# A change to a kernel

A Trainium2 kernel in raw Bass. Each change is traced through the code before it is run; then its result is given, and at the end why.

## The inputs

From the reference program:

~~~python
D_MODEL = 1024
BATCH = 1
SEQ = 512
DEPTH = 2
N_A_LAYERS = DEPTH // 2
N_B_LAYERS = DEPTH - N_A_LAYERS
CONV_WIDTH = 3
N_HEADS = 16
HEAD_DIM = D_MODEL // N_HEADS
N_KV_HEADS = 4
GQA_GROUP = N_HEADS // N_KV_HEADS
CMP_BLOCK = 32
CMP_STRIDE = 16
CMP_HIDDEN = 4 * HEAD_DIM
SEL_BLOCK = 64
SEL_TOP = 16
WINDOW = 512
Q_BLOCK = 128
N_EXPERTS = 16
N_GROUPS = 4
EXPERTS_PER_GROUP = N_EXPERTS // N_GROUPS
TOP_K = 2
D_FF_EXPERT = D_MODEL // 2
ALPHA = (2 * DEPTH) ** 0.25
BETA = (8 * DEPTH) ** -0.25
LN_EPS = 1e-5
NEG = -1e30
FORCE = 1e9
kernel_name = "hybrid_shortconv_nsa_yoco_moe"
_drawn_inputs = setup_inputs
def setup_inputs(seed: int = 0) -> dict:
    key = jax.random.key(seed)
    ks = jax.random.split(key, 24)
    f32 = jnp.float32
    D = D_MODEL
    nrm = lambda k, shape, s: jax.random.normal(k, shape, f32) * s
    gate_pattern = jnp.repeat(jnp.array([0.0, 0.0, 1.0, 0.0, 0.0, 1.0], f32), D)
    return {
        "x": nrm(ks[0], (BATCH, SEQ, D), 1.0),
        "c": nrm(ks[1], (BATCH, D), 1.0),
        "ada_w": nrm(ks[2], (DEPTH, D, 6 * D), 0.1 * D ** -0.5),
        "ada_b": gate_pattern[None, :] + nrm(ks[3], (DEPTH, 6 * D), 0.02),
        "ln_g": 1.0 + nrm(ks[4], (DEPTH, 2, D), 0.02),
        "ln_b": nrm(ks[5], (DEPTH, 2, D), 0.02),
        "conv_w_in": nrm(ks[6], (N_A_LAYERS, D, 3 * D), D ** -0.5),
        "conv_w": nrm(ks[7], (N_A_LAYERS, CONV_WIDTH, D), CONV_WIDTH ** -0.5),
        "conv_b": nrm(ks[8], (N_A_LAYERS, D), 0.02),
        "conv_w_out": nrm(ks[9], (N_A_LAYERS, D, D), BETA * D ** -0.5),
        "w_kv": nrm(ks[10], (D, 6 * N_KV_HEADS * HEAD_DIM), D ** -0.5),
        "cmp_pe": nrm(ks[11], (2, CMP_BLOCK, HEAD_DIM), 0.02),
        "cmp_w1": nrm(ks[12], (2, CMP_BLOCK * HEAD_DIM, CMP_HIDDEN), (CMP_BLOCK * HEAD_DIM) ** -0.5),
        "cmp_b1": nrm(ks[13], (2, CMP_HIDDEN), 0.02),
        "cmp_w2": nrm(ks[14], (2, CMP_HIDDEN, HEAD_DIM), CMP_HIDDEN ** -0.5),
        "cmp_b2": nrm(ks[15], (2, HEAD_DIM), 0.02),
        "w_qg": nrm(ks[16], (N_B_LAYERS, D, N_HEADS * HEAD_DIM + 3 * N_HEADS), D ** -0.5),
        "b_g": nrm(ks[17], (N_B_LAYERS, 3 * N_HEADS), 0.02),
        "w_o": nrm(ks[18], (N_B_LAYERS, N_HEADS * HEAD_DIM, D), BETA * (N_HEADS * HEAD_DIM) ** -0.5),
        "router_w": nrm(ks[19], (D, N_EXPERTS), D ** -0.5),
        "router_bias": nrm(ks[20], (N_EXPERTS,), 0.01),
        "w_gu": nrm(ks[21], (DEPTH, N_EXPERTS, D, 2 * D_FF_EXPERT), D ** -0.5),
        "w_down": nrm(ks[22], (DEPTH, N_EXPERTS, D_FF_EXPERT, D), BETA * D_FF_EXPERT ** -0.5),
    }
def setup_inputs(seed=0):
    import zlib
    import numpy as np
    out = dict(_drawn_inputs(seed))
    spreads = {}
    factors = {'cmp_pe': 13.681, 'cmp_b1': 5.288, 'cmp_b2': 4.704, 'b_g': 26.675}
    for name, (base, spread) in spreads.items():
        noise = np.random.default_rng([zlib.crc32(name.encode()), seed]).standard_normal(out[name].shape)
        drawn = base * np.exp(spread * noise) if base else spread * noise
        out[name] = __import__('jax').numpy.asarray(drawn.astype(out[name].dtype))
    for name, factor in factors.items():
        out[name] = (out[name] * factor).astype(out[name].dtype)
    return out
~~~

## The kernel

This version passes the check below. Parts that the changes do not touch are left out, as marked.

~~~python
from contextlib import ExitStack
import concourse.bass as bass
from concourse import mybir
F32 = mybir.dt.float32
F32R = mybir.dt.float32r
BF16 = mybir.dt.bfloat16
U32 = mybir.dt.uint32
ALU = mybir.AluOpType
ACT = mybir.ActivationFunctionType
AX_X = mybir.AxisListType.X
P = 128
BANK = 512
D = 1024
SEQ = 512
DEPTH = 2
KD = D // P
TT = SEQ // P
NH, HD, NKV = 16, 64, 4
GQA = NH // NKV
NCMP, CMP_STRIDE, CMP_BLOCK = 31, 16, 32
NE, NG, EPG, FF = 16, 4, 4, 512
# ... lines 22 to 26 left out
NSPLIT = 3
# ... lines 28 to 33 left out
def hybrid_trunk(nc, x, c, ada_w, ada_b, ln_g, ln_b, conv_w_in, conv_w, conv_b, conv_w_out,
# ... lines 35 to 53 left out
    B_O = B_Q + len(qw)
# ... lines 55 to 58 left out
    with ExitStack() as ctx:
# ... lines 60 to 64 left out
        def at(name, shape, dt, offset):
            return nc.alloc_sbuf_tensor_at(name, shape, dt, offset=offset)
# ... lines 67 to 73 left out
        class Count:
            pool = {}
            def __init__(self, name, total=0):
                if name not in Count.pool:
                    Count.pool[name] = [sem(name), 0]
                self.sem, self.base = Count.pool[name]
                Count.pool[name][1] += total
            def at(self, value):
                return self.sem, self.base + value
# ... lines 83 to 87 left out
        KB = 1024
        X0 = region(16416)
        U0 = region(32 * KB)
        V0 = region(32 * KB)
        S0 = region(40 * KB + 128)
        A0 = region(12 * KB)
        rows = at("rows", [P, 3, D], F32, A0)
        ident = new("ident", [P, P], F32)
        identb = new("identb", [P, P], BF16)
        ones_col = new("ones_col", [P, 1], F32)
        eps_col = new("eps_col", [P, 1], F32)
        fold = new("fold", [P, NE], F32)
# ... lines 100 to 104 left out
        ln_mv = new("ln_mv", [P, TT, 8], F32)
# ... lines 106 to 111 left out
        acol = new("acol", [P, KD], F32)
        bcol = new("bcol", [P, KD], F32)
        rbias = new("rbias", [P, NE], F32)
        xt = at("xt", [P, TT, D], F32, X0)
# ... lines 116 to 119 left out
        u_t = at("u_t", [P, KD, SEQ], F32, U0 + 16 * KB)
# ... lines 121 to 128 left out
        us = at("us", [P, 2, D], F32, S0 + 32 * KB)
        arow = at("arow", [P, D], F32, U0)
        brow = at("brow", [P, D], F32, U0 + 4 * KB)
# ... lines 132 to 136 left out
        bank = [ctx.enter_context(nc.psum_tensor(f"bank{i}", [P, BANK], F32)) for i in range(8)]
# ... lines 138 to 147 left out
        dve_step = sem("dve_step")
# ... lines 149 to 163 left out
        def row(key):
            return rows[:, row_slot(key), :]
        def wait_row(eng, key):
            eng.wait_ge(row_in[row_slot(key)], 16 * (row_count(key) + 1))
        def row_free(eng, *keys):
            for key in keys:
                eng.sem_inc(row_used[row_slot(key)], 1)
# ... lines 171 to 174 left out
        def split_hi(act, b):
            act.wait_ge(raw_in[b % NRAW], 16 * (b // NRAW + 1))
            if b >= NSPLIT:
                act.wait_ge(blk_used, b - NSPLIT + 1)
            nc.scalar.activation(w_hi[:, b % NSPLIT, :], raw[:, b % NRAW, :], ACT.Copy).then_inc(hi_done, 1)
        def split_lo(dve, b):
            dve.wait_ge(hi_done, b + 1)
            s = b % NRAW
            nc.vector.tensor_tensor(w_lo[:, s, :], raw[:, s, :], w_hi[:, b % NSPLIT, :].bitcast(F32),
                                    ALU.subtract).then_inc(lo_done, 1)
# ... lines 185 to 188 left out
        def link(eng, count, step, ins):
            ins.then_inc(step, 1)
            count[0] += 1
            eng.wait_ge(step, count[0])
        dve_n = [0]
# ... lines 194 to 346 left out
        def row_load(pool, key):
# ... lines 348 to 356 left out
            pool.dma_start(row(key), src.partition_broadcast(P)).then_inc(row_in[row_slot(key)], 16)
# ... lines 358 to 388 left out
        def mod_rows(act, s, j, banks):
# ... lines 390 to 394 left out
            for h in range(2):
                nc.scalar.activation(dst[:, h * BANK:(h + 1) * BANK], banks[h][0:1, :],
                                     ACT.Copy).then_inc(s.row_made.sem, 1)
        class Turn:
            def __init__(self, ready=None, banks=(4, 5, 6, 7), split=True):
                self.banks = banks
                self.ready = ready or Count("turn_ready", TT)
                self.turned = Count("turn_turned", 2 * TT)
                self.hi, self.lo = Count("turn_hi", 2 * TT), Count("turn_lo", 2 * TT * split)
        def turn_pe(pe, s, src, i):
            pe.wait_ge(*s.ready.at(i + 1))
            for h in range(2):
# ... lines 407 to 409 left out
                for q in range(4):
                    t = nc.tensor.transpose(bank[s.banks[n % 4]][:, q * P:(q + 1) * P],
                                            src[:, (4 * h + q) * P:(4 * h + q + 1) * P], ident[:])
                t.then_inc(s.turned.sem, 1)
        def turn_act(act, s, dst_hi, i):
            for h in range(2):
                n = 2 * i + h
                act.wait_ge(*s.turned.at(n + 1))
                nc.scalar.activation(dst_hi[:, 4 * h:4 * h + 4, i * P:(i + 1) * P],
# ... lines 419 to 425 stand in the diff
                    pe.wait_ge(*s.hi.at(n - 3))
                for q in range(4):
                    t = nc.tensor.transpose(bank[s.banks[n % 4]][:, q * P:(q + 1) * P],
                                            src[:, (4 * h + q) * P:(4 * h + q + 1) * P], ident[:])
                t.then_inc(s.turned.sem, 1)
        def turn_pe_cols(pe, s, i):
            pe.wait_ge(*s.ready.at(i + 1))
# ... lines 433 to 440 left out
        def turn_act_cols(act, s, g, b, i):
            t = slice(i * P, (i + 1) * P)
            for h in range(2):
                n = 2 * i + h
                act.wait_ge(*s.turned.at(n + 1))
                for q in range(4):
                    k = 4 * h + q
                    m = nc.scalar.activation(u_t[:, k, t], bank[s.banks[n % 4]][:, q * P:(q + 1) * P], ACT.Identity,
                                             bias=b[:, k:k + 1], scale=g[:, k:k + 1])
                m.then_inc(x_full, 1)
            for h in range(2):
                act.wait_ge(x_full, 2 * i + h + 1)
                nc.scalar.activation(u_hi[:, 4 * h:4 * h + 4, t], u_t[:, 4 * h:4 * h + 4, t], ACT.Copy).then_inc(s.hi.sem, 1)
        def turn_dve_cols(dve, s, i):
            t = slice(i * P, (i + 1) * P)
            for h in range(2):
                part = (slice(None), slice(4 * h, 4 * h + 4), t)
                dve.wait_ge(*s.hi.at(2 * i + h + 1))
                nc.vector.tensor_tensor(u_lo[part], u_t[part], u_hi[part].bitcast(F32), ALU.subtract).then_inc(s.lo.sem, 1)
        def turn_dve(dve, s, dst_hi, dst_lo, i):
            for h in range(2):
                n = 2 * i + h
                dve.wait_ge(*s.hi.at(n + 1))
                part = (slice(None), slice(4 * h, 4 * h + 4), slice(i * P, (i + 1) * P))
                nc.vector.tensor_tensor(dst_lo[part], bank[s.banks[n % 4]][:].rearrange("p (k t) -> p k t", k=4),
                                        dst_hi[part].bitcast(F32), ALU.subtract).then_inc(s.lo.sem, 1)
        def modulate(dve, s, l, sc, sh, i):
# ... lines 468 to 473 left out
            m = nc.vector.scalar_tensor_tensor(out=u, in0=row(("mod", l, sc)), scalar=1.0, in1=xt[:, i, :],
                                               op0=ALU.add, op1=ALU.mult)
            link(dve, dve_n, dve_step, m)
            m = nc.vector.tensor_tensor(u, u, row(("mod", l, sh)), ALU.add).then_inc(s.ready.sem, 1)
            if i == TT - 1:
                dve.wait_ge(*s.ready.at(TT))
                row_free(dve, ("mod", l, sc), ("mod", l, sh))
# ... lines 481 to 488 stand in the diff
                b.then_inc(dve_step, 1)
                dve_n[0] += 1
            dve.wait_ge(dve_step, dve_n[0])
            nc.vector.bn_aggr(ln_mv[:, i, 0:2], ln_stat[:, i, :].rearrange("p (a b) -> p a b", b=6)
                              ).then_inc(s.stat.sem, 1)
        def norm_root(act, s, i):
# ... lines 495 to 500 stand in the diff
            nc.vector.tensor_scalar(ln_mv[:, i, 4:5], ln_mv[:, i, 0:1], ln_mv[:, i, 3:4], -1.0, ALU.mult,
                                    ALU.mult).then_inc(s.coef.sem, 1)
        def norm_apply(act, s, i):
            act.wait_ge(*s.coef.at(i + 1))
            nc.scalar.activation(xt[:, i, :], xt[:, i, :], ACT.Identity, bias=ln_mv[:, i, 4:5],
                                 scale=ln_mv[:, i, 3:4]).then_inc(s.norm.sem, 1)
        def norm_rows_pool(pool, s, turn):
            wait_row(pool, ("g", s.l, s.w))
            wait_row(pool, ("b", s.l, s.w))
            pool.wait_ge(*turn.lo.at(2 * TT))
            for i in range(TT):
                nc.gpsimd.tensor_tensor(xt[:, i, :], xt[:, i, :], row(("g", s.l, s.w)), ALU.mult).then_inc(s.gain.sem, 1)
                pool.wait_ge(*s.gain.at(i + 1))
                nc.gpsimd.tensor_tensor(xt[:, i, :], xt[:, i, :], row(("b", s.l, s.w)), ALU.add).then_inc(s.done.sem, 1)
            row_free(pool, ("g", s.l, s.w))
            row_load(pool, ("mod", 1, SC1))
            pool.wait_ge(*s.done.at(TT))
            row_free(pool, ("b", s.l, s.w))
            row_load(pool, ("mod", 1, SH1))
        def norm_last_dve(dve, s, i):
# ... lines 521 to 523 left out
            dve.wait_ge(*s.stat.at(i + 1))
            nc.vector.scalar_tensor_tensor(out=xt[:, i, :], in0=xt[:, i, :], scalar=ln_mv[:, i, 0:1],
                                           in1=row(("g", s.l, s.w)), op0=ALU.subtract, op1=ALU.mult).then_inc(s.gain.sem, 1)
            dve.wait_ge(*s.root.at(i + 1))
            nc.vector.reciprocal(ln_mv[:, i, 3:4], ln_mv[:, i, 2:3]).then_inc(s.coef.sem, 1)
            dve.wait_ge(*s.gain.at(i + 1))
            dve.wait_ge(*s.coef.at(i + 1))
            nc.vector.scalar_tensor_tensor(out=xt[:, i, :], in0=xt[:, i, :], scalar=ln_mv[:, i, 3:4],
# ... lines 532 to 539 stand in the diff
                self.b0, self.mm, self.res = b0, Count("proj_mm", 2 * (TT - 1)), Count("proj_gated", 2 * TT)
        def proj_pe(pe, s, b0, free, between):
            for n in range(2):
                for kh in range(2):
                    b = b0 + 2 * n + kh
# ... lines 545 to 549 left out
                    if n == 1 and kh == 0:
                        cols_pe(pe, moes[0])
                    for i in range(TT):
                        if n == 0 and kh == 1 and i == 0:
# ... lines 554 to 559 stand in the diff
                            m = mm3(bank[s.banks[4 * n + i]][:], v_hi[:, k, t], v_lo[:, k, t], wh[:, kk, :], wl[:, kk, :],
                                    start=(k == 0), stop=(k == KD - 1))
                        if kh == 1 and i < TT - 1:
# ... lines 563 to 566 left out
        def proj_residual(dve, s, ln, n, i):
            if n == 0 and i == 0:
                wait_row(dve, ln.gate)
            if i < TT - 1:
                dve.wait_ge(*s.mm.at((TT - 1) * n + i + 1))
            else:
                dve.wait_ge(blk_used, s.b0 + 2 * n + 2)
# ... lines 574 to 578 left out
            nc.vector.scalar_tensor_tensor(out=xt[:, i, h], in0=xt[:, i, h], scalar=ALPHA, in1=y,
                                           op0=ALU.mult, op1=ALU.add).then_inc(s.res.sem, 1)
        conv_c, conv_z, conv_t, conv_v, conv_hi, conv_lo = (sem("conv_" + n) for n in ("c", "z", "t", "v", "hi", "lo"))
# ... lines 582 to 633 left out
        def conv_act(act):
            for b in range(N_CIN):
# ... lines 636 to 640 left out
                if kh == 1:
                    if part == 0:
                        for m in range(4):
# ... lines 644 to 648 left out
                            nc.scalar.activation(ct[:, m, :], conv_bank(g, m)[:], ACT.Copy).then_inc(conv_c, 1)
                    if part == 1:
                        for m in range(4):
                            q = 4 * half + m
                            act.wait_ge(conv_z, q + 1)
                            nc.scalar.activation(ct[:, m, :], z[:, m, 2:2 + SEQ], ACT.Identity,
                                                 bias=small[:, C_CB + q:C_CB + q + 1],
                                                 scale=small[:, C_CW + 16 + q:C_CW + 17 + q]).then_inc(conv_t, 1)
                    if part == 2:
                        for m in range(4):
                            q = 4 * half + m
                            act.wait_ge(conv_v, q + 1)
                            nc.scalar.activation(v_hi[:, q, :], ct[:, m, :], ACT.Copy).then_inc(conv_hi, 1)
# ... lines 662 to 665 left out
        def v_lo_dve(dve, half):
            for m in range(4):
                q = 4 * half + m
                dve.wait_ge(conv_hi, q + 1)
                nc.vector.tensor_tensor(v_lo[:, q, :], ct[:, m, :], v_hi[:, q, :].bitcast(F32),
                                        ALU.subtract).then_inc(conv_lo, 1)
        def conv_dve(dve):
            for b in range(N_CIN):
# ... lines 674 to 691 left out
                if kh == 1 and part == 1:
                    for tap in (1, 0):
                        for m in range(4):
# ... lines 695 to 701 left out
                            t.then_inc(dve_step, 1)
                            dve_n[0] += 1
                        dve.wait_ge(dve_step, dve_n[0])
                if kh == 1 and part == 2 and not half:
                    v_lo_dve(dve, half)
            ada_macs(dve, ada_a, sum(MACS), 6 * KD - sum(MACS))
# ... lines 708 to 725 stand in the diff
            dve.wait_ge(*s.logit.at(1))
            nc.vector.tensor_copy(mod_cols[:].rearrange("p i k -> p (i k)"), bank[s.proj_banks[7]][:, 0:6 * KD]
                                  ).then_inc(s.pre.sem, 1)
            dve.wait_ge(*s.pre.at(1))
            dve.wait_ge(*s.pre_in.at(16 * 10))
            sc, sh, g, b = (mod_cols[:, i, :] for i in range(4))
            link(dve, dve_n, dve_step, nc.vector.scalar_tensor_tensor(out=acol[:], in0=sc, scalar=1.0, in1=g,
                                                                      op0=ALU.add, op1=ALU.mult))
            link(dve, dve_n, dve_step, nc.vector.scalar_tensor_tensor(out=bcol[:], in0=sc, scalar=1.0, in1=b,
                                                                      op0=ALU.add, op1=ALU.mult))
            nc.vector.tensor_tensor(bcol[:], bcol[:], sh, ALU.add).then_inc(s.pre.sem, 1)
# ... lines 737 to 745 stand in the diff
            nc.vector.scalar_tensor_tensor(out=arow[:], in0=us[:, 1, :], scalar=1.0, in1=row(("g", l, 0)),
                                           op0=ALU.add, op1=ALU.mult).then_inc(s.pre.sem, 1)
            link(dve, dve_n, dve_step, nc.vector.scalar_tensor_tensor(
                out=us[:, 0, :], in0=us[:, 1, :], scalar=1.0, in1=row(("b", l, 0)), op0=ALU.add, op1=ALU.mult))
            dve.wait_ge(*s.pre.at(4))
            nc.vector.tensor_tensor(brow[:], us[:, 0, :], brow[:], ALU.add).then_inc(s.pre.sem, 1)
            dve.wait_ge(x_back, 16 * TT * times)
            split_lo(dve, b0 + 1 + NSPLIT)
# ... lines 754 to 769 stand in the diff
            row_load(pool, ("g", l, 0))
            row_load(pool, ("b", l, 0))
            mod_stored(pool, mod_order.index((l, SC2)))
            pool.dma_start(us[:, 1, :], scratch["mods"][mod_order.index((l, SC2)), :].partition_broadcast(P)
                           ).then_inc(s.pre_in.sem, 16)
        def front_pool(pool, s):
            l = s.l
            mod_stored(pool, mod_order.index((l, SH2)))
            pool.dma_start(brow[:], scratch["mods"][mod_order.index((l, SH2)), :].partition_broadcast(P)
                           ).then_inc(s.pre_in.sem, 16)
            for i, src in enumerate((scratch["mods"][mod_order.index((l, SC2)), :],
                                     scratch["mods"][mod_order.index((l, SH2)), :], ln_g[l, 0], ln_b[l, 0],
                                     ln_g[l, 1], ln_b[l, 1])):
# ... lines 783 to 802 stand in the diff
        sg = at("sg", [P, FF], F32, V0 + 8 * KB)
        hh = at("hh", [P, FF], F32, V0 + 10 * KB)
        ye = at("ye", [P, 2, D], F32, V0 + 12 * KB)
        xe_hi = at("xe_hi", [P, 2, KD, P], F32R, S0)
        xe_lo = at("xe_lo", [P, 2, KD, P], F32R, S0 + 8 * KB)
        ht_hi = at("ht_hi", [P, 4, P], F32R, S0 + 16 * KB)
# ... lines 809 to 815 left out
        def rnew(name, shape, dt=F32):
# ... lines 817 to 821 left out
            assert rat[0] <= S0 + 30 * KB
            return at(name, shape, dt, here)
# ... lines 824 to 830 stand in the diff
        tmp = rnew("tmp", [P, TT, NE])
        oh1 = rnew("oh1", [P, TT, NE])
# ... lines 833 to 838 left out
        col = rnew("col", [P, 8, TT])
# ... lines 840 to 847 left out
        longest_u = rnew("longest_u", [P, 1], U32)
        class Moe:
# ... lines 850 to 860 stand in the diff
                each = {n: Count("moe_" + n, NE + (n == "oh_made")) for n in (
                    "oh_made", "tok_mm", "tok_made", "xg_turned", "xe_hi_made", "xe_lo_made", "sg_made", "h_made",
# ... lines 863 to 865 left out
                self.gated, self.res = Count("moe_gated", TT), Count("moe_res", TT)
                self.turn = (turn_moe0, turn_moe1)[l]
                self.u_out = [Count(f"moe_u_out{i}", 32) for i in range(2)]
                self.xg_in = [Count(f"moe_xg_in{i}", 8 * NE) for i in range(2)]
                self.y_out = [Count(f"moe_y_out{i}", 16 * (PAIRS - i)) for i in range(2)]
                self.yg_in = [Count(f"moe_yg_in{i}", 32) for i in range(TT)]
        moes = [Moe(l) for l in range(DEPTH)]
# ... lines 873 to 882 stand in the diff
                if k % 4 == 0:
                    pe.wait_ge(*s.turn.hi.at(2 * i + k // 4 + 1))
                q = k % 4
                m = nc.tensor.matmul(bank[s.proj_banks[5 + i % 2]][32 * q:32 * (q + 1), 0:P], rws[:, k, :], u_t[:, k, t],
                                     start=(k < 4), stop=(k >= 4), skip_group_check=True)
# ... lines 888 to 904 stand in the diff
            pe.wait_ge(*s.pre_in.at(16 * 10))
# ... lines 906 to 929 stand in the diff
            go(V.tensor_tensor(aff[:], aff[:], bc(col[:, 1, :], full, 2), ALU.mult))
            go(V.tensor_tensor(bia[:], aff[:], bc(rbias[:], full, 1), ALU.add))
            b4 = bia[:].rearrange("p i (g e) -> p (i g) e", e=EPG)
# ... lines 933 to 950 left out
            V.tensor_tensor(chosen[:], oh1[:], oh2[:], ALU.add).then_inc(s.chose.sem, 1)
# ... lines 952 to 958 left out
            dve.wait_ge(*s.posd.at(1))
            go(V.tensor_copy(pos[:], bank[5][:, 0:TT * NE].rearrange("p (i e) -> p i e", e=NE)))
            go(V.tensor_scalar(tmp[:], chosen[:], -4096.0, 4096.0, ALU.mult, ALU.add))
            V.tensor_tensor(posm[:, 0:NE, :].rearrange("p e i -> p i e"), tmp[:], pos[:], ALU.add).then_inc(s.listed.sem, 1)
        def places_dve(dve, s):
            def go(ins):
                link(dve, dve_n, dve_step, ins)
            V = nc.vector
            full = [P, TT, NE]
            for k, oh in enumerate((oh1, oh2)):
                dve.wait_ge(*s.listed.at(1))
# ... lines 970 to 974 left out
            V.tensor_reduce(longest[:], bank[5][:, TT * NE:(TT + 1) * NE], AX_X, ALU.max).then_inc(s.listed.sem, 1)
            dve.wait_ge(*s.listed.at(2))
            V.tensor_copy(longest_u[:], longest[:]).then_inc(s.listed.sem, 1)
        def pass_rows(dve):
            def go(ins):
                link(dve, dve_n, dve_step, ins)
# ... lines 981 to 991 left out
        def places_pe(pe, s):
            pe.wait_ge(*s.chose.at(1))
# ... lines 994 to 1043 left out
        def rows_dve(dve, s, pair, p):
            dve.wait_ge(*s.xe_hi_made.at(2 * pair + p + 1))
            for h in range(2):
                m = nc.vector.tensor_tensor(xe_lo[:, p, 4 * h:4 * h + 4, :],
                                            bank[6 + h][:].rearrange("p (k t) -> p k t", k=4),
                                            xe_hi[:, p, 4 * h:4 * h + 4, :].bitcast(F32), ALU.subtract)
            m.then_inc(s.xe_lo_made.sem, 1)
# ... lines 1051 to 1060 left out
        def step_load(sp, s, pair, p, first=0, last=False):
# ... lines 1062 to 1269 left out
        def over_dve(dve, s):
            o, n = overs[s.l], [0]
            def go(ins):
                link(dve, n, o.step, ins)
            V = nc.vector
            with if_over(dve, s):
                dve.wait_ge(blk_used, s.b0 + EBLK * NE)
# ... lines 1277 to 1296 left out
                wait_row(dve, s.ln.gate)
                dve.wait_ge(*s.ln0.done.at(TT))
                for i in range(TT):
                    go(V.tensor_tensor(over_y[:, i, :], over_y[:, i, :], row(s.ln.gate), ALU.mult))
                    go(V.scalar_tensor_tensor(out=xt[:, i, :], in0=over_y[:, i, :], scalar=1.0 / ALPHA,
                                              in1=xt[:, i, :], op0=ALU.mult, op1=ALU.add))
        def moe_sp(sp, s, next_blocks):
            load_part(sp, s, 0, 0, -2, w_gu, 0, 0)
            load_part(sp, s, 0, 0, -1, w_gu, 0, 1)
            load_part(sp, s, 0, 0, 0, w_gu, 0, 2)
            load_part(sp, s, 0, 0, 1, w_gu, 0, 3)
# ... lines 1308 to 1314 stand in the diff
            with sp.Fori(1, PAIRS - 1) as pair:
                step_load(sp, s, pair, 0)
                step_load(sp, s, pair, 1)
# ... lines 1318 to 1322 left out
        def moe_pool(pool, s):
            for p in range(2):
                pool.wait_ge(*s.u_out[p].at(32))
            for e in range(NE):
                gather(pool, s, e // 2, e % 2)
                if e == 2:
                    row_load(pool, ("mod", s.l, G2))
                    pool.wait_ge(*s.ln0.done.at(TT))
# ... lines 1331 to 1335 left out
            pool.wait_ge(*s.listed.at(2))
# ... lines 1337 to 1342 left out
            if s.l == 0:
                norm_rows_pool(pool, s.ln, turn_x)
# ... lines 1345 to 1350 stand in the diff
            over_act(act, s)
            step_hi(act, s, PAIRS - 1, 1, 4)
            for i in range(TT):
                norm_root(act, s.ln, i)
                if s.l == 0:
                    norm_apply(act, s.ln, i)
# ... lines 1357 to 1359 left out
        def moe_dve(dve, s):
            route_dve(dve, s)
            dve.wait_ge(*s.listed.at(1))
            one_hot(dve, s, 0, 0)
# ... lines 1364 to 1372 stand in the diff
            begin_dve(dve, s)
            all_experts(dve, expert_dve, s)
            over_dve(dve, s)
            step_lo(dve, s, PAIRS - 1, 1, 4)
            wait_row(dve, s.ln.gate)
# ... lines 1378 to 1394 left out
        def end_residual(dve, s, i):
# ... lines 1396 to 1402 left out
            nc.vector.scalar_tensor_tensor(out=xt[:, i, :], in0=xt[:, i, :], scalar=ALPHA, in1=y, op0=ALU.mult,
                                           op1=ALU.add).then_inc(s.res.sem, 1)
            dve.wait_ge(*s.res.at(i + 1))
        def combine_pe(pe, s, i):
# ... lines 1407 to 1418 left out
            for h in range(2):
                c_ = slice(h * BANK, (h + 1) * BANK)
                m = nc.tensor.matmul(bank[2 * (i % 2) + h][:], woh_t[:, i, :], ye[:, 1, c_], start=False, stop=True)
            m.then_inc(s.comb.sem, 1)
# ... lines 1423 to 1431 stand in the diff
            all_experts(pe, expert_pe, s)
            over_pe(pe, s)
            for i in range(TT):
# ... lines 1435 to 1497 left out
        def kv_first_pe(pe, kh, wh, wl):
            if kh == 0:
                pe.wait_ge(*moes[0].gated.at(TT))
                for m in range(4):
                    nc.tensor.matmul(bank[m][:], identb[:], before_b[:, 0:1].to_broadcast([P, SEQ]), start=True, stop=False,
                                     skip_group_check=True)
            for half in range(2) if kh == 0 else (None,):
# ... lines 1505 to 1509 left out
                for m in range(4):
                    c_ = slice(m * P, (m + 1) * P)
                    for kk in range(4):
                        k = 4 * kh + kk
                        nc.tensor.matmul(bank[m][:, t], wh[:, kk, c_], u_lo[:, k, t], start=False, stop=False,
                                         skip_group_check=True)
                        nc.tensor.matmul(bank[m][:, t], wl[:, kk, c_], u_hi[:, k, t], start=False, stop=False,
                                         skip_group_check=True)
# ... lines 1518 to 1595 left out
        def flat_dve(dve, i):
# ... lines 1597 to 1601 left out
            for h in range(NKV):
                b0 = (h % 2) * HD
# ... lines 1604 to 1656 left out
        def gelu_act(act, i):
            act.wait_ge(blk_used, B_CMP[i] + 2)
            for hc in range(HC):
                nc.scalar.activation(h1[:, i, hc, :], cmp_bank(i, hc)[:, 0:NC4], ACT.Gelu_apprx_tanh,
                                     bias=small[:, C_B1 + 2 * i + hc:C_B1 + 2 * i + hc + 1]).then_inc(gelu_made, 1)
# ... lines 1662 to 1682 left out
        SCALE = HD ** -0.5
# ... lines 1684 to 1717 left out
        def q_heads_act(act, g, c_):
# ... lines 1719 to 1722 left out
            for h in range(2):
                part = slice(h * HD, (h + 1) * HD)
                nc.scalar.activation(q2[part, g % 2, 2 * c_ + h, :], q_bank(g, c_)[part, :], ACT.Copy,
                                     scale=SCALE).then_inc(q_hi, 1)
# ... lines 1727 to 1781 left out
        def scores_pe(pe, u):
# ... lines 1783 to 1786 left out
            if is_cmp(u):
# ... lines 1788 to 1790 left out
                for i in range(TT):
                    for h in range(GQA):
# ... lines 1793 to 1795 left out
                        m = nc.tensor.matmul(o_, q, kc2_lo[:, g, :], start=False, stop=(i == TT - 1 and h == GQA - 1),
                                             skip_group_check=True)
# ... lines 1798 to 1814 left out
        def values_pe(pe, us_):
# ... lines 1816 to 1819 left out
            if kind == 0:
                if pair >= 2:
                    pe.wait_ge(att_olo, pair - 1)
                for x in range(2):
                    nc.tensor.matmul(o[x * HD:(x + 1) * HD, :], vcz[:, g, hh_ + x, :], prob_ct[:], start=True, stop=False,
                                     skip_group_check=True)
# ... lines 1826 to 1834 left out
        def o_hi_act(act, pair):
            act.wait_ge(att_v, 5 * pair + 5)
            nc.scalar.activation(v_chunk(pair, 0), bank[5 + pair % 2][:], ACT.Copy).then_inc(att_oh, 1)
# ... lines 1838 to 1864 left out
        wo = Proj("wo", B_O, (0, 1, 2, 7, 3, 4, 5, 6))
        def out_tile_pe(pe, n, kh, i):
# ... lines 1867 to 1872 left out
                    pe.wait_ge(*ada_b2.row_made.at(8))
            if n == 1 and kh == 0 and i == 0:
                pe.wait_ge(att_tc, NU)
# ... lines 1876 to 1881 stand in the diff
            t = slice(i * P, (i + 1) * P)
            for kk in range(4):
                k = 4 * kh + kk
# ... lines 1885 to 1890 left out
            elif kh == 1:
                m.then_inc(wo.mm.sem, 1)
# ... lines 1893 to 1925 left out
        def exp_act(act, u):
# ... lines 1927 to 1934 left out
            for q, (br, i, c0) in enumerate(PIECES[kind]):
                w = (i + 1) * P
                m = nc.scalar.activation(prob[:, n % 3, c0:c0 + w], bank[u % 3][:, c0:c0 + w], ACT.Exp,
                                         bias=snm[:, u % 4, q:q + 1], accum_out=asum[:, u % 4, q:q + 1])
# ... lines 1939 to 2018 left out
        def scale_pool(pool, u):
# ... lines 2020 to 2023 left out
            else:
                for q, (br, i, c0) in enumerate(PIECES[kind]):
                    part = prob[:, n % 3, c0:c0 + (i + 1) * P]
                    gate = gates[:, i, GQA * g + hh_, 1 + br:2 + br]
# ... lines 2028 to 2299 left out
~~~

## The check

Each version is built for the chip and then run in the instruction-level simulator with its race detector on. The run must end, and the outputs must be finite and agree with the reference within bounds. A version can fail by a data race, a semaphore race, a deadlock, NaN or inf, wrong values, a read of memory that it has not written, or a refusal by the build. The simulator fills memory that was never written with NaN and refuses most reads of bytes that still belong to an earlier tile.

## Change 1, to the kernel above

~~~diff
--- before.py
+++ after.py
@@ -419,7 +419,6 @@
                                      bank[s.banks[n % 4]][:].rearrange("p (k t) -> p k t", k=4),
                                      ACT.Copy).then_inc(s.hi.sem, 1)
         def turn_pe_plain(pe, s, src, i):
-            pe.wait_ge(*s.ready.at(i + 1))
             for h in range(2):
                 n = 2 * i + h
                 if n >= 4:
@@ -481,8 +480,8 @@
         class Norm:
             def __init__(self, l, w):
                 self.l, self.w, self.gate = l, w, ("mod", l, (G1, G2)[w])
-                (self.stat, self.root, self.coef, self.norm, self.gain, self.done) = (
-                    Count("ln_" + n, TT) for n in ("stat", "root", "coef", "norm", "gain", "done"))
+                self.stat, self.gain, self.done = (Count("ln_" + n, TT) for n in ("stat", "gain", "done"))
+                self.root, self.coef, self.norm = (Count("ln_" + n, TT if w else 1) for n in ("root", "coef", "norm"))
         def norm_stats(dve, s, i):
             for h in range(2):
                 b = nc.vector.bn_stats(ln_stat[:, i, 6 * h:6 * h + 6], xt[:, i, h * BANK:(h + 1) * BANK])
@@ -495,6 +494,12 @@
             act.wait_ge(*s.stat.at(i + 1))
             nc.scalar.activation(ln_mv[:, i, 2:3], ln_mv[:, i, 1:2], ACT.Sqrt, bias=eps_col[:, 0:1]
                                  ).then_inc(s.root.sem, 1)
+        def roots_act(act, s):
+            act.wait_ge(*s.stat.at(TT))
+            nc.scalar.activation(ln_mv[:, :, 2], ln_mv[:, :, 1], ACT.Sqrt, bias=eps_col[:, 0:1]).then_inc(s.root.sem, 1)
+        def scales_dve(dve, s):
+            dve.wait_ge(*s.root.at(1))
+            nc.vector.reciprocal(ln_mv[:, :, 3], ln_mv[:, :, 2]).then_inc(s.coef.sem, 1)
         def norm_coef(dve, s, i):
             dve.wait_ge(*s.root.at(i + 1))
             link(dve, dve_n, dve_step, nc.vector.reciprocal(ln_mv[:, i, 3:4], ln_mv[:, i, 2:3]))
@@ -532,8 +537,8 @@
                                            in1=row(("b", s.l, s.w)), op0=ALU.mult, op1=ALU.add).then_inc(s.done.sem, 1)
         norms = {(l, w): Norm(l, w) for l in range(DEPTH) for w in range(2)}
         turn_u, turn_moe0, turn_x, turn_q, turn_moe1 = (
-            None, Turn(norms[0, 0].norm, (0, 1, 2, 3), False), Turn(norms[0, 1].norm), Turn(None, (2, 3, 6, 7)),
-            Turn(norms[1, 0].norm, (0, 1, 2, 7), False))
+            None, Turn(norms[0, 0].stat, (0, 1, 2, 3), False), Turn(norms[0, 1].norm), Turn(None, (2, 3, 6, 7)),
+            Turn(norms[1, 0].stat, (0, 1, 2, 7), False))
         class Proj:
             def __init__(self, tag, b0, banks):
                 self.banks = banks
@@ -554,6 +559,8 @@
                             pe.wait_ge(conv_lo, 2 * 4)
                         if n == 1 and kh == 0 and i == TT - 1:
                             pe.wait_ge(*moes[0].pre.at(1))
+                        if n == 1 and kh == 1 and i == 0:
+                            weight_sums_pe(pe, moes[0], s)
                         for kk in range(4):
                             k = 4 * kh + kk
                             t = slice(i * P, (i + 1) * P)
@@ -708,18 +715,35 @@
         def front_act(act, s, b0):
             for b in range(b0, b0 + 2):
                 split_hi(act, b + NSPLIT)
+            act.wait_ge(*s.pre.at(5))
+            for k in range(KD):
+                m = nc.scalar.activation(dga[:, k, :], ident[:], ACT.Copy, scale=acol[:, k:k + 1])
+            m.then_inc(s.ab_made.sem, 1)
+            nc.scalar.activation(ab[0:2, :], brow[0:2, :], ACT.Copy).then_inc(s.ab_made.sem, 1)
+            act.wait_ge(*s.ab_made.at(2))
+            nc.scalar.activation(ab[0:1, :], arow[0:1, :], ACT.Copy, scale=-1.0).then_inc(s.ab_made.sem, 1)
             split_hi(act, b0 + 2 + NSPLIT)
-            for i in range(TT):
-                norm_root(act, s.ln0, i)
-                norm_apply(act, s.ln0, i)
-                if i >= 1:
-                    turn_act(act, s.turn, u_t, i - 1)
+            turn_act(act, s.turn, u_t, 0)
+            turn_act(act, s.turn, u_t, 1)
+            part_act(act, s, 0)
+            turn_act(act, s.turn, u_t, 2)
+            part_act(act, s, 1)
+            roots_act(act, s.ln0)
+            turn_act(act, s.turn, u_t, 3)
+            part_act(act, s, 2)
+            part_act(act, s, 3)
+        def u_rows_act(act, s):
+            act.wait_ge(*s.stats_turned.at(1))
+            nc.scalar.activation(ms[0:2, :], bank[s.row_banks[3]][0:2, :], ACT.Copy).then_inc(s.stats_copied.sem, 1)
+            split_hi(act, s.b0 + 1)
+            act.wait_ge(*s.ln0.coef.at(1))
+            for i in range(1, TT):
                 if i >= 2:
-                    part_act(act, s, i - 2)
-            part_act(act, s, TT - 2)
-            turn_act(act, s.turn, u_t, TT - 1)
-            part_act(act, s, TT - 1)
-            split_hi(act, b0 + 3 + NSPLIT)
+                    act.wait_ge(*s.u_out[i % 2].at(16))
+                for h in range(2):
+                    act.wait_ge(*s.u_mm.at(2 * (i - 1) + h + 1))
+                    nc.scalar.activation(us[:, i % 2, h * BANK:(h + 1) * BANK], bank[s.row_banks[2 * (i % 2) + h]][:], ACT.Copy,
+                                         scale=ln_mv[:, i, 3:4]).then_inc(s.u_made.sem, 1)
         def front_dve(dve, s, proj, b0, times):
             l, ln = s.l, s.ln0
             split_lo(dve, b0 + NSPLIT)
@@ -737,9 +761,11 @@
             dve.wait_ge(*s.pre.at(2))
             link(dve, dve_n, dve_step, nc.vector.memset(rws[:], 0.0))
             nc.vector.tensor_tensor(rws[:, :, 0:NE], rw[:], bc(acol[:], [P, KD, NE], 2), ALU.mult).then_inc(s.pre.sem, 1)
-            dve.wait_ge(*s.pre.at(2))
             link(dve, dve_n, dve_step, nc.vector.tensor_tensor(rwb[:], rw[:], bc(bcol[:], [P, KD, NE], 2), ALU.mult))
-            nc.vector.tensor_reduce(rwb_sum[:], rwb[:].rearrange("p k e -> p e k"), AX_X, ALU.add
+            dve.wait_ge(*s.pre.at(3))
+            nc.vector.tensor_reduce(rwb_sum[:, 0, :], rws[:, :, 0:NE].rearrange("p k e -> p e k"), AX_X, ALU.add
+                                    ).then_inc(s.rwb_made.sem, 1)
+            nc.vector.tensor_reduce(rwb_sum[:, 1, :], rwb[:].rearrange("p k e -> p e k"), AX_X, ALU.add
                                     ).then_inc(s.rwb_made.sem, 1)
             wait_row(dve, ("g", l, 0))
             wait_row(dve, ("b", l, 0))
@@ -754,16 +780,27 @@
             for i in range(TT):
                 proj_residual(dve, proj, ln, 0, i)
             split_lo(dve, b0 + 2 + NSPLIT)
+            centre_dve(dve, s)
             for i in range(TT):
                 proj_residual(dve, proj, ln, 1, i)
                 if i >= 1:
-                    norm_coef(dve, ln, i - 1)
-                dve.wait_ge(*proj.res.at(TT + i + 1))
-                norm_stats(dve, ln, i)
-                if i == TT - 1:
-                    row_free(dve, ln.gate)
-            norm_coef(dve, ln, TT - 1)
-            split_lo(dve, b0 + 3 + NSPLIT)
+                    dve.wait_ge(*proj.res.at(TT + i))
+                    norm_stats(dve, ln, i - 1)
+            row_free(dve, ln.gate)
+            dve.wait_ge(*proj.res.at(2 * TT))
+            norm_stats(dve, ln, TT - 1)
+            scales_dve(dve, ln)
+            dve.wait_ge(*ln.coef.at(1))
+            link(dve, dve_n, dve_step, nc.vector.scalar_tensor_tensor(
+                out=us[:, 0, :], in0=xt[:, 0, :], scalar=ln_mv[:, 0, 0:1], in1=arow[:], op0=ALU.subtract, op1=ALU.mult))
+            nc.vector.scalar_tensor_tensor(out=us[:, 0, :], in0=us[:, 0, :], scalar=ln_mv[:, 0, 3:4], in1=brow[:],
+                                           op0=ALU.mult, op1=ALU.add).then_inc(ln.norm.sem, 1)
+        def centre_dve(dve, s):
+            dve.wait_ge(*s.logit.at(2))
+            o = bank[s.proj_banks[0]]
+            nc.vector.scalar_tensor_tensor(out=rws[:, :, 0:NE], in0=bc(o[:, 0:NE], [P, KD, NE], 1), scalar=-1.0 / D,
+                                           in1=rws[:, :, 0:NE], op0=ALU.mult, op1=ALU.add).then_inc(s.rwb_made.sem, 1)
+            nc.vector.tensor_copy(lgc[:], o[:, NE:2 * NE]).then_inc(s.rwb_made.sem, 1)
         def front_rows_pool(pool, s):
             l = s.l
             row_load(pool, ("mod", l, G1))
@@ -783,20 +820,12 @@
                 pool.dma_start(mod_r[KD * i:KD * (i + 1), :], src.rearrange("(k p) -> k p", p=P)).then_inc(s.pre_in.sem, 16)
             pool.dma_start(rw[:], router_w.rearrange("(k p) n -> p k n", p=P)).then_inc(s.pre_in.sem, 16)
             pool.dma_start(rbias[:], router_bias.partition_broadcast(P)).then_inc(s.pre_in.sem, 16)
-            for i in range(TT):
-                u = us[:, i % 2, :]
-                pool.wait_ge(*s.ln0.norm.at(i + 1))
-                pool.wait_ge(*s.pre.at(5))
-                if i >= 2:
-                    pool.wait_ge(*s.u_out[i % 2].at(16))
-                nc.gpsimd.tensor_tensor(u, xt[:, i, :], arow[:], ALU.mult).then_inc(s.u_made.sem, 1)
-                pool.wait_ge(*s.u_made.at(2 * i + 1))
-                nc.gpsimd.tensor_tensor(u, u, brow[:], ALU.add).then_inc(s.u_made.sem, 1)
         def x_rows_dve(dve, s, i):
-            dve.wait_ge(*s.u_made.at(2 * i + 2))
-            nc.vector.tensor_tensor(xt[:, i, :], xt[:, i, :], row(("g", s.l, 0)), ALU.mult).then_inc(s.ln0.gain.sem, 1)
+            nc.vector.scalar_tensor_tensor(out=xt[:, i, :], in0=xt[:, i, :], scalar=ln_mv[:, i, 0:1], in1=row(("g", s.l, 0)),
+                                           op0=ALU.subtract, op1=ALU.mult).then_inc(s.ln0.gain.sem, 1)
             dve.wait_ge(*s.ln0.gain.at(i + 1))
-            nc.vector.tensor_tensor(xt[:, i, :], xt[:, i, :], row(("b", s.l, 0)), ALU.add).then_inc(s.ln0.done.sem, 1)
+            nc.vector.scalar_tensor_tensor(out=xt[:, i, :], in0=xt[:, i, :], scalar=ln_mv[:, i, 3:4], in1=row(("b", s.l, 0)),
+                                           op0=ALU.mult, op1=ALU.add).then_inc(s.ln0.done.sem, 1)
         PAIRS = NE // 2
         R0 = S0 + 24 * KB
         xg = at("xg", [P, 2, D], F32, V0)
@@ -824,7 +853,11 @@
         rw = at("rw", [P, KD, NE], F32, U0 + 13 * KB)
         rws = at("rws", [P, KD, 2 * NE], F32, U0 + 13 * KB + 512)
         rwb = at("rwb", [P, KD, NE], F32, U0 + 13 * KB + 1536)
-        rwb_sum = at("rwb_sum", [P, NE], F32, U0 + 15 * KB)
+        rwb_sum = at("rwb_sum", [P, 2, NE], F32, U0 + 15 * KB)
+        lgc = at("lgc", [P, NE], F32, U0 + 15 * KB + 128)
+        dga = at("dga", [P, KD, P], F32, S0)
+        ab = at("ab", [2, D], F32, S0 + 4 * KB)
+        ms = at("ms", [2, SEQ], F32, S0 + 8 * KB)
         lgt = at("lgt", [P, 2, P], F32, S0 + 20 * KB)
         aff = rnew("aff", [P, TT, NE])
         bia = rnew("bia", [P, TT, NE])
@@ -850,11 +883,14 @@
             def __init__(self, l):
                 self.l, self.b0, self.ln, self.ln0 = l, B_MOE[l], norms[l, 1], norms[l, 0]
                 self.proj_banks = ((0, 1, 2, 3, 4, 5, 6, 7), (0, 1, 2, 7, 3, 4, 5, 6))[l]
-                self.pre_in, self.pre, self.u_made = Count("moe_pre_in", 16 * 10), Count("moe_pre", 5), Count("moe_u_made", 2 * TT)
+                self.pre_in, self.pre, self.u_made = Count("moe_pre_in", 16 * 10), Count("moe_pre", 5), Count("moe_u_made", 2 * (TT - 1))
+                self.row_banks = ((0, 1, 2, 3), (0, 1, 2, 6))[l]
+                self.ab_made, self.u_mm = Count("moe_oh_made", 3), Count("moe_tok_mm", 2 * (TT - 1))
+                self.stats_turned, self.stats_copied = Count("moe_h_turned", 1), Count("moe_sg_made", 1)
                 self.u, self.y = scratch[f"u{l}"], scratch[f"y{l}"]
-                once = {n: Count("moe_" + n, 1) for n in ("rwb_made", "exp_in", "expd", "chose", "posd")}
+                once = {n: Count("moe_" + n, 4 if n == "rwb_made" else 1) for n in ("rwb_made", "exp_in", "expd", "chose", "posd")}
                 self.rwb_made, self.exp_in, self.expd, self.chose, self.posd = once.values()
-                self.listed, self.logit = Count("moe_listed", 3), Count("moe_logit", 1 + TT)
+                self.listed, self.logit = Count("moe_listed", 3), Count("moe_logit", 2 + TT)
                 self.part_made, self.part_copied = Count("moe_comb", TT), Count("moe_gated", TT)
                 self.end_ready = Count("moe_end_ready", 2)
                 self.comb = Count("moe_comb", TT)
@@ -873,10 +909,9 @@
         def bc(ap, shape, axis):
             return ap.unsqueeze(axis).to_broadcast(shape)
         def router_pe(pe, s, proj, i):
-            if i == 0:
-                pe.wait_ge(*s.pre.at(3))
-                pe.wait_ge(*proj.res.at(TT + 3))
-            if i >= 2:
+            if i < 2:
+                pe.wait_ge(*proj.res.at(TT + 2 + i))
+            else:
                 pe.wait_ge(*s.part_copied.at(i - 1))
             t = slice(i * P, (i + 1) * P)
             for k in range(KD):
@@ -888,17 +923,41 @@
             m.then_inc(s.part_made.sem, 1)
         def logits_pe(pe, s, proj, i):
             if i == 0:
-                pe.wait_ge(*s.rwb_made.at(1))
                 pe.wait_ge(const_v, FOLD_MADE)
             pe.wait_ge(*s.part_copied.at(i + 1))
             o = bank[s.proj_banks[4]][:, i * NE:(i + 1) * NE]
-            nc.tensor.matmul(o, ones_col[:, 0:1].to_broadcast([P, P]), rwb_sum[:], start=True, stop=False)
-            m = nc.tensor.matmul(o, lgt[:, i % 2, :], fold[:], start=False, stop=True)
-            m.then_inc(s.logit.sem, 1)
+            nc.tensor.matmul(o, lgt[:, i % 2, :], fold[:], start=True, stop=True).then_inc(s.logit.sem, 1)
+        def weight_sums_pe(pe, s, proj):
+            pe.wait_ge(*proj.res.at(1))
+            pe.wait_ge(*s.rwb_made.at(2))
+            nc.tensor.matmul(bank[s.proj_banks[0]][:, 0:2 * NE], ones_col[:, 0:1].to_broadcast([P, P]),
+                             rwb_sum[:].rearrange("p a e -> p (a e)"), start=True, stop=True).then_inc(s.logit.sem, 1)
+        def stats_rows_pe(pe, s):
+            pe.wait_ge(*s.ln0.root.at(1))
+            for i in range(TT):
+                m = nc.tensor.transpose(bank[s.row_banks[3]][0:2, i * P:(i + 1) * P], ln_mv[:, i, 0:3:2], ident[:])
+            m.then_inc(s.stats_turned.sem, 1)
+        def u_row_pe(pe, s, i):
+            t = slice(i * P, (i + 1) * P)
+            if i == 1:
+                pe.wait_ge(*s.ab_made.at(3))
+            for h in range(2):
+                o = bank[s.row_banks[2 * (i % 2) + h]]
+                if i == 1 and h == 1:
+                    pe.wait_ge(*s.stats_copied.at(1))
+                if i == 3:
+                    pe.wait_ge(*s.u_made.at(h + 1))
+                for q in range(4):
+                    nc.tensor.matmul(o[:, q * P:(q + 1) * P], u_t[:, 4 * h + q, t], dga[:, 4 * h + q, :], start=(q == 0),
+                                     stop=False, skip_group_check=True)
+                if i == 1 and h == 0:
+                    pe.wait_ge(*s.stats_copied.at(1))
+                nc.tensor.matmul(o[:], ms[0:2, t], ab[0:2, h * BANK:(h + 1) * BANK], start=False, stop=True,
+                                 skip_group_check=True).then_inc(s.u_mm.sem, 1)
         def part_act(act, s, i):
             act.wait_ge(*s.part_made.at(i + 1))
             if i >= 2:
-                act.wait_ge(*s.logit.at(i))
+                act.wait_ge(*s.logit.at(i + 1))
             nc.scalar.activation(lgt[:, i % 2, :], bank[s.proj_banks[5 + i % 2]][:, 0:P], ACT.Copy
                                  ).then_inc(s.part_copied.sem, 1)
         def cols_pe(pe, s):
@@ -906,24 +965,38 @@
             nc.tensor.transpose(bank[s.proj_banks[7]][:, 0:6 * KD], mod_r[:], ident[0:6 * KD, 0:6 * KD]
                                 ).then_inc(s.logit.sem, 1)
         def front_pe(pe, s, proj):
-            pe.wait_ge(*proj.res.at(TT))
-            turn_pe_plain(pe, s.turn, xt[:, 0, :], 0)
-            for i in range(TT):
-                router_pe(pe, s, proj, i)
-                if i + 1 < TT:
-                    turn_pe_plain(pe, s.turn, xt[:, i + 1, :], i + 1)
-                logits_pe(pe, s, proj, i)
+            pe.wait_ge(*s.rwb_made.at(4))
+            for i in range(2):
+                pe.wait_ge(*proj.res.at(TT + i + 1))
+                turn_pe_plain(pe, s.turn, xt[:, i, :], i)
+            router_pe(pe, s, proj, 0)
+            pe.wait_ge(*proj.res.at(TT + 3))
+            turn_pe_plain(pe, s.turn, xt[:, 2, :], 2)
+            router_pe(pe, s, proj, 1)
+            logits_pe(pe, s, proj, 0)
+            pe.wait_ge(*proj.res.at(TT + 4))
+            turn_pe_plain(pe, s.turn, xt[:, 3, :], 3)
+            router_pe(pe, s, proj, 2)
+            logits_pe(pe, s, proj, 1)
+            router_pe(pe, s, proj, 3)
+            logits_pe(pe, s, proj, 2)
+            logits_pe(pe, s, proj, 3)
+            stats_rows_pe(pe, s)
+            u_row_pe(pe, s, 1)
+            u_row_pe(pe, s, 2)
         def route_dve(dve, s):
             def go(ins):
                 link(dve, dve_n, dve_step, ins)
             V = nc.vector
             full, grp = [P, TT, NE], [P, TT, NG]
-            dve.wait_ge(*s.logit.at(1 + TT))
+            dve.wait_ge(*s.logit.at(2 + TT))
             if s.l == 0:
                 dve.wait_ge(*ada_a.stored.at(16 * 6))
             lg = bank[s.proj_banks[4]][:, 0:TT * NE].rearrange("p (i e) -> p i e", e=NE)
-            go(V.tensor_reduce(col[:, 0, :], lg, AX_X, ALU.max))
-            V.tensor_tensor(aff[:], lg, bc(col[:, 0, :], full, 2), ALU.subtract).then_inc(s.exp_in.sem, 1)
+            go(V.tensor_tensor(bia[:], lg, bc(ln_mv[:, :, 3], full, 2), ALU.mult))
+            go(V.tensor_tensor(bia[:], bia[:], bc(lgc[:], full, 1), ALU.add))
+            go(V.tensor_reduce(col[:, 0, :], bia[:], AX_X, ALU.max))
+            V.tensor_tensor(aff[:], bia[:], bc(col[:, 0, :], full, 2), ALU.subtract).then_inc(s.exp_in.sem, 1)
             dve.wait_ge(*s.expd.at(1))
             go(V.tensor_reduce(col[:, 1, :], aff[:], AX_X, ALU.add))
             go(V.reciprocal(col[:, 1, :], col[:, 1, :]))
@@ -1308,7 +1381,7 @@
             load_part(sp, s, 0, 0, 2, w_gu, 1, 0)
             load_part(sp, s, 0, 0, 3, w_gu, 1, 1)
             for i in range(TT):
-                sp.wait_ge(*s.u_made.at(2 * i + 2))
+                sp.wait_ge(*(s.u_made.at(2 * i) if i else s.ln0.norm.at(1)))
                 sp.dma_start(s.u[i * P:(i + 1) * P, :], us[:, i % 2, :]).then_inc(s.u_out[i % 2].sem, 16)
             step_load(sp, s, 0, 0, first=4)
             step_load(sp, s, 0, 1)
@@ -1345,6 +1418,7 @@
         def moe_act(act, s):
             act.wait_ge(*s.exp_in.at(1))
             nc.scalar.activation(aff[:], aff[:], ACT.Exp).then_inc(s.expd.sem, 1)
+            u_rows_act(act, s)
             rows_act(act, s, 0, 0)
             begin_act(act, s)
             all_experts(act, expert_act, s)
@@ -1364,9 +1438,10 @@
             one_hot(dve, s, 0, 1)
             list_dve(dve, s, 0, 0)
             list_dve(dve, s, 0, 1)
+            split_lo(dve, s.b0 + 1)
             x_rows_dve(dve, s, 0)
+            rows_dve(dve, s, 0, 0)
             x_rows_dve(dve, s, 1)
-            rows_dve(dve, s, 0, 0)
             x_rows_dve(dve, s, 2)
             x_rows_dve(dve, s, 3)
             places_dve(dve, s)
@@ -1423,9 +1498,10 @@
         def moe_pe(pe, s, proj):
             front_pe(pe, s, proj)
             places_pe(pe, s)
+            u_row_pe(pe, s, 3)
             list_pe(pe, s, 0, 0)
             list_pe(pe, s, 0, 1)
-            pe.wait_ge(*s.turn.hi.at(2 * TT))
+            pe.wait_ge(*s.u_made.at(2 * (TT - 1)))
             pe.wait_ge(*s.tok_made.at(2))
             rows_pe(pe, s, 0, 0)
             begin_pe(pe, s)
@@ -1876,6 +1952,8 @@
                 cols_pe(pe, moes[1])
             if n == 1 and kh == 0 and i == TT - 1:
                 pe.wait_ge(*moes[1].pre.at(1))
+            if n == 1 and kh == 1 and i == 0:
+                weight_sums_pe(pe, moes[1], wo)
             o = bank[wo.banks[4 * n + i]]
             wh = w_hi[:, b % NSPLIT, :].rearrange("p (k n) -> p k n", k=4)
             wl = w_lo[:, b % NRAW, :].rearrange("p (k n) -> p k n", k=4)
~~~

### Trace

1. Hunks in order.
- `turn_pe_plain`: drops its `ready` wait.
- `Norm`: `root`, `coef`, `norm` total 1 for w=0, TT for w=1. New `roots_act`, `scales_dve`.
- `turn_moe0`/`turn_moe1`: `ready` is now `stat`.
- `proj_pe`: `weight_sums_pe` at n=1, kh=1, i=0.
- `front_act`: builds `dga`, `ab`; turns raw x; one Sqrt. `u_rows_act` writes `us` rows 1..3 from PSUM.
- `front_dve`: two sums, `centre_dve`, reordered stats, `us` row 0.
- `front_pool`: row arithmetic removed. `x_rows_dve`: two fused operations on raw x.
- Buffers: `rwb_sum` 128 B, `lgc` at U0+15K+128, `dga` S0..4K, `ab` S0+4..8K, `ms` S0+8..10K.
- `Moe`: `row_banks` and new Counts on old semaphores; `logit` 2+TT, `rwb_made` 4, `u_made` 6.
- PE front, router, logits, `stats_rows_pe`, `u_row_pe`; `route_dve` scales and offsets; `moe_sp`, `moe_act`, `moe_dve`, `moe_pe` order; `out_tile_pe` gets `weight_sums_pe`.

2. Algebra. With A=`arow`, B=`brow`, u = r(x-m)A + B = r(xA - mA + B/r). `ms` row 0 is field 0 (mean), row 1 field 2 (root), from `ln_mv[:, i, 0:3:2]`. `ab` row 0 becomes -A by `scale=-1.0`, row 1 stays B. The diagonal matmul gives xA for chunk 4h+q in columns q*P. `scale=ln_mv[:, i, 3:4]` multiplies by r. The result is right. For the router, w - sum(w)/D makes x·w' = (x-m)·w; `lgc` takes columns NE:2NE, the sum of B·rw; `route_dve` forms lg*r + lgc. Correct.

3. Norm counts. Pool order is (0,0),(0,1),(1,0),(1,1). `ln_root` gets 1, 4, 1, 4 increments from `roots_act`, then four `norm_root`, and so on. `ln_coef` matches likewise. `ln_norm`: the `us[:, 0, :]` operation 1, `norm_apply` 4, then 1; the base of (1,0) is 5. `stat` is 4 each. Closed by the new totals.

4. Logit counts. `cols_pe` gives 1, `weight_sums_pe` 2, tiles 3..6. `part_act` i=2 reuses `lgt` slot 0 and needs tile 0's logits, value 3: `s.logit.at(i + 1)` is 3; i=3 gives 4. Route waits 6. `rwb_made`: two reductions, centring, copy, thus 4, which `front_pe` waits for. `rws` is written under pre 3, awaited before the first reduction; `rwb` is linked.

5. Bank of the weight sums. Does bank 0 still hold projection tile (0,0)? `pe.wait_ge(*proj.res.at(1))` says it was consumed. Next writer is the transpose n=0 in bank 0; `pe.wait_ge(*s.rwb_made.at(4))` puts it after DVE's reads. In layer 1 `proj_banks[0]` is again 0, while wo's n=1 banks are 3,4,5,6. Cycle? DVE issues the sums and residual (0,0) before it waits logit 2 in `centre_dve`; PE already signalled logit 1 in the kh=0 block. No cycle.

6. Removed `ready` wait. Tiles 0..3 are raw x after residual (1,i): counts TT+1..TT+4, each awaited in `front_pe`. Nothing now writes xt until `x_rows_dve`, which follows route's wait on all logits, so PE's reads are over. Router banks: i=0 uses proj bank 5, whose tile is (1,1), freed by res TT+2, the value awaited; i=1 uses bank index 6, TT+3. i=2 and 3 wait part_copied 1 and 2. Logits bank index 4 needs TT+1. All hold.

7. ACT/PE interleave. ACT: turn 0, 1, part 0, turn 2, part 1, roots, turn 3, part 2, part 3. PE: turn 0, 1, router 0, turn 2, router 1, logits 0, turn 3, router 2, logits 1, router 3, logits 2, 3. Part 2 needs logits 0, which needs part 0. Part 3 needs logits 1, which needs part 1. Roots needs only DVE stats, which need residuals. DVE's `split_lo(b0 + 2 + NSPLIT)` needs ACT's matching split, behind pre 5, which DVE has already issued. No cycle.

8. `row_free(dve, ln.gate)` now precedes the wait on res 2*TT. Could the last residual still read the gate? The final `scalar_tensor_tensor` takes `y`; the lines that form it with the gate are left out. After residual 3, `norm_stats(2)` runs `dve.wait_ge(dve_step, dve_n[0])`, so a gate multiply sent through `link` has completed. The last visible operation reads `y` and xt only.

9. Row matmuls. i=1 uses row_banks 2,3; i=2 uses 0,1; i=3 uses 2,3. Before i=1, router 3 waited hi 8, so turn banks are read out. Statistics sit in row_banks[3]; `stats_copied` is awaited before h=1 writes it. i=3 waits u_made h+1. `start=(q == 0)` clears the bank's bits; q=1..3 overwrite other columns, then the K=2 matmul adds, which agrees with the Trainium skill's PSUM page on has_written. Layer 1 uses (0,1,2,6); bank 6 held `cols_pe` output and residual (1,3), both read. List banks are in left-out lines.

10. `us` slots. Row 0 by DVE, SP waits norm 1; i=2 waits u_out[0] 16; i=3 waits u_out[1] 16; SP waits 2, 4, 6. ACT increments 6 in all. Pool waits 32 each, two DMAs each. Sound.

11. Shared semaphores. `ab_made` shares `moe_oh_made`: could `one_hot` satisfy `ab_made.at(3)`? `one_hot` needs posd, from `places_pe`, after `u_row_pe(1)` on PE; no. `u_mm` precedes tok_mm on PE in order. h_turned and sg_made increments come first, before the experts'.

12. Deadlock across engines. ACT after Exp waits stats_turned, already issued by PE before `u_row_pe(1)`. Row 2 needs SP's store of row 0, and `split_lo(dve, s.b0 + 1)` stands behind `list_dve`, which needs `list_pe`, behind `u_row_pe(3)`. The waits in `u_row_pe(3)` are u_made 1 and 2, produced by row 1 without waiting for a `us` store. It unwinds.

13. Is `s.b0 + 1` the block of the removed `b0 + 3 + NSPLIT`? That needs the callers' b0 and B_MOE, both left out. ACT and DVE use the same new index; no printed line contradicts it.

14. Space. `dga`, `ab`, `ms` end at S0+10K; `xe_hi`/`xe_lo` reuse them after `u_made.at(6)` on PE. ACT writes `dga` after pre 5, which follows `cols_pe` in block n=1, after conv_lo 8 (layer 0) and att_tc NU (layer 1). Any overlay on `lgc`, or on `u_t` during `one_hot`, is left out.

15. Operands: ACT Copy with a [P,1] scale is legal by the ScalarE page (pointer scale, SBUF or PSUM input). `centre_dve` has one PSUM tensor input. K=2 operands start at partition 0.

16. Forecast: a pass. The riskiest new access is `u_row_pe` i=3 over banks ACT reads, closed by `pe.wait_ge(*s.u_made.at(h + 1))`. Remaining doubt lies in the moved split's block index and unseen overlays.

Verdict before the run: it passes the check (chance of passing: 73 in 100).

### Result

The version read memory that it had not written, or went out of bounds.

~~~text
RuntimeError: Attempt to read data for sbuf tensor raw_49 (id: 6) accessed memory that's potentially conflicting with
  - w_lo_50 (line 66, 
~~~

## Trying a fix

The message, cut after `line 66, `, says a read of `raw_49` met bytes held by `w_lo_50`. Both are indexed by `b % NRAW`, so they likely share bytes, and `split_lo` replaces a raw block by its low part. `front_act` and `front_dve` split `b0 + NSPLIT` to `b0 + 2 + NSPLIT`, which is b0+3 to b0+5. `proj_pe` uses four blocks, b0 to b0+3, so `s.b0` is likely b0+4, and b0+5 is `s.b0 + 1`. The change removed the split of b0+6, yet its moved calls name `s.b0 + 1`. That block is thus split twice, and the second `split_hi` reads raw where the low part stands. Step 13 left this index open. The repair must name `s.b0 + 2` on both engines; mending one would pair different blocks. No other printed call repeats the slip.

~~~diff
--- before.py
+++ after.py
@@ -736,5 +736,5 @@
             act.wait_ge(*s.stats_turned.at(1))
             nc.scalar.activation(ms[0:2, :], bank[s.row_banks[3]][0:2, :], ACT.Copy).then_inc(s.stats_copied.sem, 1)
-            split_hi(act, s.b0 + 1)
+            split_hi(act, s.b0 + NSPLIT - 1)
             act.wait_ge(*s.ln0.coef.at(1))
             for i in range(1, TT):
@@ -1439,5 +1439,5 @@
             list_dve(dve, s, 0, 0)
             list_dve(dve, s, 0, 1)
-            split_lo(dve, s.b0 + 1)
+            split_lo(dve, s.b0 + NSPLIT - 1)
             x_rows_dve(dve, s, 0)
             rows_dve(dve, s, 0, 0)
~~~

Both engines now split blocks b0+3 to b0+6 once each and in order, so `hi_done` and `lo_done` keep their counts. `split_hi` then waits for `blk_used` of the last projection block, which PE reaches before the row matmuls. No buffer or semaphore total changes. The remaining risk is a second fault the early stop hid, such as an overlay on `u_t` or `ms`, or a raw load ordered behind the `us` stores. A pass is more likely than not. Chance of passing: 72 in 100.

The patched version passed the check.

The pass confirms that the two moved splits named the wrong block and that `s.b0 + NSPLIT - 1` is the right one; the patched version was not run on a chip. The patch cures the fault, adds no order and keeps the whole change. The try guessed at left-out lines when it set `s.b0` at b0+4 and let `raw` and `w_lo` share bytes. Neither edit was run alone.

## Why change 1 failed

The rule that decides the case: a slot of `raw` may be split once per load, because the split is in place, and every block needs one split before its use. The rule comes from the code's slot indexing, and from the message, which finds `w_lo` on the bytes of `raw`. Before the change, the front's consecutive block numbers kept it.

A chip would be harmed (not run): `w_hi` of the repeated block would be overwritten with a copy of the low part, and `s.b0 + 2` would have no split. `hi_done` and `lo_done` receive the same number of increments, so these two counters would not reveal it.

The trace in hindsight. Step 13 asked the deciding question, "Is `s.b0 + 1` the block of the removed `b0 + 3 + NSPLIT`?", and closed it with "no printed line contradicts it". The printed lines were enough for strong suspicion: `NSPLIT = 3`, four projection blocks in `proj_pe`, and three splits left in the front. The old index is the new one only if `s.b0` were `b0 + 5`, which leaves a block between projection and experts with no user.

That step checked only that ACT and DVE agreed with each other. It did not ask whether the sequence of split blocks stayed without repeat or gap. Step 12 carried the same index into its deadlock argument and tested only its waits, which a repeated block meets early. Step 16 named the doubt but ranked an already ordered bank reuse above it. In the patched version the check found no second fault behind this one.

To carry over. When a change moves a weight split and renames its block from one base to another, list every block split before and after in one numbering and look for a repeat or a gap, because a repeated in-place split meets all its waits.
